# A change to a kernel

A Trainium2 kernel in raw Bass. Each change is traced through the code before it is run; then its result is given, and at the end why.

## The inputs

From the reference program:

~~~python
D_MODEL = 1024
BATCH = 1
SEQ = 512
DEPTH = 1
DEC_BATCH = 8
DEC_SEQ = 1
PAST_LEN = 512
PAGE_SIZE = 128
SSD_HEADS = 16
SSD_HEAD_DIM = 64
SSD_WIDTH = SSD_HEADS * SSD_HEAD_DIM
SSD_GROUPS = 2
SSD_STATE = 128
SSD_CONV = 4
SSD_CONV_DIM = SSD_WIDTH + 2 * SSD_GROUPS * SSD_STATE
SSD_CHUNK = 128
SC_WIDTH = 512
SC_CONV = 3
SB_HEADS = 8
SB_HEAD_DIM = 64
SB_WIDTH = SB_HEADS * SB_HEAD_DIM
SB_BLOCK = 128
SB_BIAS_INIT = -6.0
N_BRANCHES = 3
D_FF = 2816
EPS = 1e-6
IN_SPLITS = (N_BRANCHES * D_MODEL, SSD_WIDTH, SSD_CONV_DIM, SSD_HEADS,
             SC_WIDTH, SC_WIDTH, SC_WIDTH, SB_WIDTH, SB_WIDTH, SB_WIDTH)
IN_COLS = sum(IN_SPLITS)
kernel_name = "hybrid_ssd_shortconv_stickbreaking_macaron_step"
~~~

The reference program's inputs, by name, type and shape:

~~~text
x_prompt: float32 [1, 512, 1024]
x_sample: float32 [8, 1, 1024]
cache_sb_k: float32 [1, 40, 128, 8, 64]
cache_sb_v: float32 [1, 40, 128, 8, 64]
page_table: int32 [8, 4]
state_ssd: float32 [1, 8, 16, 64, 128]
state_ssd_conv: float32 [1, 8, 3, 1536]
state_sc_conv: float32 [1, 8, 2, 512]
ffn1_norm: float32 [1, 1024]
ffn1_w_gate: float32 [1, 1024, 2816]
ffn1_w_up: float32 [1, 1024, 2816]
ffn1_w_down: float32 [1, 2816, 1024]
mix_norm: float32 [1, 1024]
w_in: float32 [1, 1024, 8720]
gate_bias: float32 [1, 3072]
ssd_conv_w: float32 [1, 4, 1536]
ssd_conv_b: float32 [1, 1536]
ssd_dt_bias: float32 [1, 16]
ssd_a_log: float32 [1, 16]
ssd_d: float32 [1, 16]
ssd_norm: float32 [1, 1024]
sc_conv_w: float32 [1, 3, 512]
sb_q_norm: float32 [1, 64]
sb_k_norm: float32 [1, 64]
sb_logit_bias: float32 [1, 8]
w_proj_a: float32 [1, 1024, 1024]
w_proj_b: float32 [1, 512, 1024]
w_proj_c: float32 [1, 512, 1024]
w_out: float32 [1, 1024, 1024]
ffn2_norm: float32 [1, 1024]
ffn2_w_gate: float32 [1, 1024, 2816]
ffn2_w_up: float32 [1, 1024, 2816]
ffn2_w_down: float32 [1, 2816, 1024]
~~~

## The kernel

This version passes the check below. Parts that the changes do not touch are left out, as marked.

~~~python
from contextlib import ExitStack
import concourse.bass as bass
from concourse import mybir
F32 = mybir.dt.float32
F32R = mybir.dt.float32r
I32 = mybir.dt.int32
ALU = mybir.AluOpType
ACT = mybir.ActivationFunctionType
AX_X = mybir.AxisListType.X
ds = bass.ds
P = 128
D = 1024
NP = 512
NS = 8
T = NP + NS
HALF = T // 2
DT = D // P
# ... lines 18 to 20 left out
HD = 64
# ... lines 22 to 25 left out
SSD_T = SSD_HEADS * HD // P
GROUPS = 2
GT = SSD_T // GROUPS
CH = NP // P
# ... lines 30 to 45 left out
GATES = 3 * DT
G_PRE, G_K, G_V, G_POST = 4, NS, NS, 2
# ... lines 48 to 54 left out
U_DT, O_DT = U_FFN1B + 3 * DT, O_FFN1B + DT
U_ATT, O_ATT = U_DT + 1, O_DT + 1
# ... lines 57 to 65 left out
SCORE_AT = [0, 512, 1024, 896]
SCORE_W = [512, 384, 256, 128]
SCORES = 1280
SCORE_PARTS = (slice(896, SCORES), slice(0, 896))
# ... lines 70 to 73 left out
        self.sem, self.n = sem, n
    def now(self, i, k=0):
        return self.n * i + (self.n + k + 1)
    def before(self, i, k=0):
# ... lines 78 to 80 left out
        self.eng, self.sem, self.n, self.step = eng, sem, 0, 0
# ... lines 82 to 90 left out
def build(nc, ins, outs):
    ctx = ExitStack()
    with ctx:
        def sb(name, shape, dt=F32):
            return ctx.enter_context(nc.sbuf_tensor(name, shape, dt))
        def sem(name):
            return ctx.enter_context(nc.semaphore(name))
        ARENA = 128 * 1024
# ... lines 99 to 113 left out
        after = sb("after", [P, P])
# ... lines 115 to 128 left out
        ps = ctx.enter_context(nc.psum_tensor("ps", [P, 8, 512], F32))
# ... lines 130 to 144 left out
        part, _ = plan(ARENA - 4 * T * 40, ("part", [P, DT, T], F32))
# ... lines 146 to 151 left out
        zs, yb, yc, xb, qdec, dt_t, la_t, end_branch = plan(
# ... lines 153 to 155 left out
        qr, kr, vr, qh, kh, v_tok, zb, lg, spl, strict, spl_hi, spl_lo, _ = plan(
# ... lines 157 to 182 left out
        xd, xde, hin, ysq, gbuf, state_0, csb_1, csb_2, at_ = plan(
# ... lines 184 to 187 left out
        b_tok, cbb, scx, sctail, dt_end, at_ = plan(
# ... lines 189 to 225 left out
        acc_read = sem("acc_read")
# ... lines 227 to 245 left out
        def signal(name, n):
            signals.append(Signal(sem(name), n))
            return signals[-1]
# ... lines 249 to 259 left out
        sp_made = signal("sp_made", 4)
        sp_hi_ready = signal("sp_hi_ready", 4)
        sp_ready = signal("sp_ready", 4)
# ... lines 263 to 282 left out
        wd4_ready = signal("wd4_ready", 1)
# ... lines 284 to 286 left out
        pvd_done = signal("pvd_done", SLOTS)
# ... lines 288 to 312 left out
        conv_ready = signal("conv_ready", SLOTS)
        xs_ready = signal("xs_ready", SLOTS)
        xs_turned = signal("xs_turned", 2)
        xd_ready = signal("xd_ready", 2)
        states_ready = signal("states_ready", 2)
        hin_ready = signal("hin_ready", 2)
# ... lines 319 to 321 left out
        seg_ready = signal("seg_ready", 4)
        decay_ready = signal("decay_ready", 4)
        ecs_ready = signal("ecs_ready", 4)
        csc_ready = signal("csc_ready", 4)
        g_ready = signal("g_ready", 4)
        y_summed = signal("y_summed", 2)
        y_ready = signal("y_ready", 2)
# ... lines 329 to 334 stand in the diff
        late_written = [sem("late_written0"), sem("late_written1")]
        ysq_ready = sem("ysq_ready")
        ysum_ready = sem("ysum_ready")
# ... lines 338 to 356 left out
        def round_unit(u0, step, kt):
# ... lines 358 to 361 left out
            nc.scalar.activation(high(u0)[:, 0:kt, :], stage[:, s, 0:kt, :], ACT.Copy).then_inc(hi_ready, 1)
        def rest_unit(u0, step, kt):
            s = u0 % STAGES
            nc.vector.wait_ge(hi_ready, u0 + 1 + step)
            nc.vector.tensor_tensor(low(u0)[:, 0:kt, :], stage[:, s, 0:kt, :], high(u0)[:, 0:kt, :].bitcast(F32),
                                    ALU.subtract).then_inc(unit_split, 1)
        def multiply_unit(u0, step, o0, ostep, kt, rhs, start=True, stop=True, ready=None, span=None):
# ... lines 369 to 371 left out
            if begin == 0:
                if o0 == O_FFN1A + 3:
                    nc.tensor.wait_ge(rms_ready, 1)
                elif start and o0 != O_FFN1A + 2:
                    nc.tensor.wait_ge(acc_read, o0 + 1 + ostep)
                nc.tensor.wait_ge(unit_split, STAGES + u0 + 1 + step)
            for k in range(begin, end):
# ... lines 379 to 381 left out
                for n, (wt, v) in enumerate(((hi_w, hi), (hi_w, lo), (lo_w, hi))):
# ... lines 383 to 390 left out
        def take_gate(u0, o0, g, step=0):
            nc.vector.wait_ge(gate_kept[g % 2], 16 * (g // 2 + 1) + 8 * step)
            wait_unit(nc.vector, u0, step)
            nc.vector.tensor_tensor(halves(evac_buffer(g)[:, :]), acc(o0), halves(rstd[:, :]), ALU.mult
                                    ).then_inc(acc_read, 1)
# ... lines 396 to 399 left out
        def gates_stored(eng, count):
            for b in range(2):
                eng.wait_ge(gate_kept[b], 16 + 8 * count)
        def xg(k):
            return xg_hi[:, k, :], xg_lo[:, k, :]
        def wait_unit(dve, u0, step=0):
            dve.wait_ge(unit_done, SPLITS + u0 + 1 + step)
        def wait_output(eng, o0, step=0):
            eng.wait_ge(acc_read, 2 + o0 + 1 + step)
        def state_ap(dram, t):
            return dram[0, :, 2 * t:2 * t + 2].rearrange("b e p n -> (e p) b n")
        def turned_bank(t):
            return (4, 6)[t % 2]
# ... lines 413 to 422 left out
        def _(sp):
# ... lines 424 to 447 left out
            with sp.Fori(0, SB_T) as t:
                for j in range(8):
                    load_unit(U_ATT + j, 8 * t, w["w_in"][:, :, ds(t * w_in_step[j] + w_in_att[j], P)], DT)
                    if j == 5:
                        sp.wait_ge(qk_normed.sem, qk_normed.now(t, 1))
                        sp.dma_start(outs["k_t"][:, ds(t, 1), :], kh[:, :].unsqueeze(1)).then_inc(kv_written, 16)
                        sp.dma_start(outs["v_t"][:, ds(t, 1), :], vr[:, :].unsqueeze(1)).then_inc(kv_written, 16)
# ... lines 455 to 515 left out
            sp.dma_start(outs["ssd_conv_p"], xb[:, :, NP:NP + 3]).then_inc(out_written, 16)
            sp.dma_start(outs["ssd_conv_s"][:, :, 2, :], xb[:, :, 3 + NP:3 + T]).then_inc(out_written, 16)
# ... lines 518 to 520 left out
            for t in range(SSD_T):
# ... lines 522 to 524 left out
                sp.dma_start(outs["ssd_p"][:, P * t:P * t + P], hin[:, CH, :]).then_inc(hfin_written[0], 16)
# ... lines 526 to 552 left out
        def _(act):
# ... lines 554 to 565 left out
            def inverse_rms(n):
# ... lines 567 to 571 left out
                nc.scalar.activation(rstd[:, :], rstd[:, :], ACT.Exp, scale=-0.5).then_inc(rstd_ready, 1)
            def ffn_a(n, u_a, o_a):
                def turn(a, i):
                    for j in range(4):
# ... lines 576 to 588 left out
                        else:
                            nc.scalar.activation(hid_hi[:, ds(h, 1), :], prod[:, :].unsqueeze(1), ACT.Copy
# ... lines 591 to 611 left out
            round_unit(U_ATT, 0, DT)
            act.wait_ge(consts_set, CONSTS)
            nc.scalar.activation(ones_r[:, :], ones[:, :], ACT.Copy).then_inc(sums_rounded, 1)
            nc.scalar.activation(after_r[:, :], after[:, :], ACT.Copy).then_inc(sums_rounded, 1)
            inverse_rms(1)
            act.wait_ge(landed, 8 * 16)
            with act.Fori(0, SB_T) as t:
                link.loop(t, 2 + 2 * 2 * 2)
                up = 8 * t
                def rms_inverse(k, dst):
                    act.wait_ge(qk_summed.sem, qk_summed.now(t, k))
                    link(nc.scalar.activation(halves(dst), ps[:, 4 + 2 * k:6 + 2 * k, 0:HALF], ACT.Ln,
                                              bias=eps[:, 0:1], scale=1.0 / HD))
                    nc.scalar.activation(dst, dst, ACT.Exp, scale=-0.5).then_inc(qk_root.sem, 1)
                def softplus_log(e):
                    for n, part in enumerate(SCORE_PARTS):
                        act.wait_ge(z_biased.sem, z_biased.now(t, (2 + e, e)[n]))
                        link(nc.scalar.activation(lg[:, e, part], zb[:, e, part], ACT.Abs))
# ... lines 630 to 640 stand in the diff
                round_unit(U_ATT + 1, up, DT)
                round_unit(U_ATT + 2, up, DT)
                wait_output(act, O_ATT, up)
                act.wait_ge(qk_normed.sem, qk_normed.before(t, 1))
                nc.scalar.activation(sq[:, :], qr[:, :], ACT.Square).then_inc(qk_squared.sem, 1)
                round_unit(U_ATT + 3, up, DT)
                wait_output(act, O_ATT + 1, up)
                nc.scalar.activation(prod[:, :], kr[:, :], ACT.Square).then_inc(qk_squared.sem, 1)
                rms_inverse(0, sq[:, :])
                rms_inverse(1, prod[:, :])
# ... lines 651 to 662 stand in the diff
            def pass_gate(g, step=0, first=(U_GATE, O_GATE)):
                round_unit(first[0] + g + 1, step, DT)
                keep_gate(first[1] + g, g, step)
            def round_gate(g):
# ... lines 667 to 670 left out
            nc.scalar.activation(row_e, row_e, ACT.Exp, scale=-1.0).then_inc(prep_a, 1)
# ... lines 672 to 676 left out
            nc.scalar.activation(row_s, row_l, ACT.Exp, scale=-1.0).then_inc(inverse_ready, 1)
# ... lines 678 to 684 left out
            def silu_bc(g, part):
                for k in range(GROUPS):
                    act.wait_ge(bc_conved, GROUPS * g + k + 1)
                    nc.scalar.activation(part[:, k, :], part[:, k, :], ACT.Silu).then_inc(bc_silued, 1)
# ... lines 689 to 700 left out
            link(nc.scalar.activation(lgd[:, :, :, :], lgd[:, :, :, :], ACT.Exp, scale=-1.0))
# ... lines 702 to 704 left out
            nc.scalar.activation(to_end[:, :, :], to_end[:, :, :], ACT.Exp).then_inc(prep_a, 1)
# ... lines 706 to 713 left out
            def decays(t, e):
                h, slot = 2 * t + e, 2 * (t % 2) + e
                act.wait_ge(y_summed.sem, y_summed.now(0, t - 2))
                act.wait_ge(cs_landed[t % 3], 32 * (t // 3 + 1))
                row = csb[t % 3][:, e, :]
                for c in range(CH):
                    last = nc.scalar.activation(gbuf[:, slot, P * c:P * c + P], row[:, P * c:P * c + P],
                                                ACT.Relu, bias=cs_tok[:, c, h:h + 1], scale=-1.0)
                last.then_inc(seg_ready.sem, 1)
                act.wait_ge(seg_ready.sem, seg_ready.now(0, h))
# ... lines 724 to 729 stand in the diff
                nc.scalar.activation(prod[:, NP:T], scprev[:, it, 0, :], ACT.Copy, scale=sc_w[:, 0, it:it + 1]
                                     ).then_inc(first_tap, 1)
            for i in range(NS // SLOTS):
                def silu_x(b):
                    act.wait_ge(conv_ready.sem, conv_ready.now(i, b))
                    nc.scalar.activation(xb[:, ds(SLOTS * i + b, 1), 0:NP], (sq, sumsq)[b % 2][:, 0:NP].unsqueeze(1),
                                         ACT.Silu).then_inc(xs_ready.sem, 1)
                for b in range(SLOTS):
                    g, t = G0_V + b, ds(SLOTS * i + b, 1)
# ... lines 739 to 744 left out
                    nc.scalar.activation(zs[:, t, :], zs[:, t, :], ACT.Silu).then_inc(zs_ready, 1)
                silu_x(SLOTS - 1)
                keep_gate(O_GATE + G0_V + SLOTS - 1, G0_V + SLOTS - 1, SLOTS * i)
            def square_y(t):
                act.wait_ge(y_ready.sem, y_ready.now(0, t))
                if t >= 2:
                    act.wait_ge(ysum_ready, t - 1)
                nc.scalar.activation(ysq[:, t % 2, :], zs[:, t, 0:NP], ACT.Square).then_inc(ysq_ready, 1)
# ... lines 753 to 769 stand in the diff
                if t % 2 == 0:
                    round_unit(u + 2, 0, DT)
            def split_y(first, src, n, tiles):
                act.wait_ge(yprod_ready, n + 1)
                nc.scalar.activation(y_hi[:, first:first + tiles, :], src, ACT.Copy).then_inc(yhi_ready, 1)
            round_unit(U_POST + 1, 0, DT)
            act.preload_act_table(ACT.Sigmoid)
            split_y(8, yb[:, :, :], 0, 4)
            square_y(SSD_T - 1)
            round_unit(U_MERGE, 0, DT)
            keep_gate(O_POST, GATES - 2)
            split_y(12, yc[:, :, :], 1, 4)
            keep_gate(O_POST + 1, GATES - 1)
            assert G_POST == 2
# ... lines 784 to 790 left out
            for c in range(DT):
# ... lines 792 to 794 left out
                if c == 0:
                    act.preload_act_table_set("natural_log_exp_and_others")
                    for g in range(GROUPS):
                        act.wait_ge(ysum_spread, g + 1)
                        link(nc.scalar.activation(halves(ysum[:, g, :]), ps[:, 4 + 2 * g:6 + 2 * g, 0:HALF], ACT.Ln,
                                                  bias=eps[:, 0:1], scale=1.0 / (GT * P)))
                        nc.scalar.activation(ysum[:, g, :], ysum[:, g, :], ACT.Exp, scale=-0.5).then_inc(yroot_ready, 1)
                if c in (3, 6):
                    g = c // 3 - 1
                    split_y(GT * g, zs[:, GT * g:GT * g + GT, :], 2 + g, GT)
            for c in range(DT):
# ... lines 806 to 808 left out
                nc.scalar.activation(m_hi[:, c, :], (prod, silu)[c % 2][:, :], ACT.Copy).then_inc(m_hi_ready, 1)
# ... lines 810 to 815 left out
        def _(dve):
            link = Chain(dve, dve_step)
            dve.sem_inc(unit_split, STAGES)
            dve.sem_inc(acc_read, 2)
# ... lines 820 to 822 left out
            nc.vector.memset(blocks[0:HD, 0:HD], 1.0)
            nc.vector.memset(blocks[HD:P, HD:P], 1.0).then_inc(consts_set, 1)
# ... lines 825 to 833 left out
            def scaled(dst, o):
                return nc.vector.tensor_tensor(dst, acc(o), halves(rstd[:, :]), ALU.mult)
            def ffn_a(n, u_a, o_a):
                def turn(a, i):
                    for j in range(4):
# ... lines 839 to 847 left out
                        if j % 2 == 0:
                            wait_unit(dve, u, 4 * i)
                            scaled(halves(silu[:, :]), o).then_inc(acc_read, 1)
                        else:
# ... lines 852 to 854 left out
                            nc.vector.tensor_tensor(halves(prod[:, :]), acc(o), halves(silu[:, :]), ALU.mult
                                                    ).then_inc(acc_read, 1)
# ... lines 857 to 865 left out
            def add_to_x(c, o, factor, n):
                nc.vector.scalar_tensor_tensor(halves(x[:, c, :]), acc(o), factor, halves(x[:, c, :]),
                                               ALU.mult, ALU.add).then_inc(acc_read, 1)
# ... lines 869 to 895 left out
            rest_unit(U_ATT, 0, DT)
# ... lines 897 to 899 left out
            link(nc.vector.tensor_scalar(qk_g[:, 0:1], qk_g[:, 0:1], HD ** -0.5, None, ALU.mult))
            wait_unit(dve, U_DT)
            dve.wait_ge(x_saved, 16 * DT)
            nc.vector.tensor_tensor(halves(dt_t[:, :]), acc(O_DT)[0:SSD_HEADS], halves(rstd[0:SSD_HEADS, :]), ALU.mult
                                    ).then_inc(acc_read, 1)
            nc.vector.memset(xb[:, :, 0:3], 0.0)
            link(nc.vector.tensor_tensor(strict[:, :], upto[:, :], ident[:, :], ALU.subtract))
            with dve.Fori(0, SB_T) as t:
                link.loop(t, 2 * 3 + 1)
                up = 8 * t
                def take(j, dst):
                    rest_unit(U_ATT + j + 1, up, DT)
                    wait_unit(dve, U_ATT + j, up)
                    scaled(dst, O_ATT + j).then_inc(acc_read, 1)
                def take_z(j):
                    take(3 + j, zs[:, ds(2 * t + j, 1), :].rearrange("p o (a b) -> p (o a) b", a=2))
                def take_x(j):
                    take(5 + j, xb[:, ds(3 * t + j, 1), 3:3 + T].rearrange("p o (a b) -> p (o a) b", a=2))
                def bias_z(part):
                    dve.wait_ge(scored.sem, scored.now(t, part))
                    for e in range(2):
                        bias = sb_bias[:, ds(2 * t + e, 1)]
                        if part == 0:
# ... lines 923 to 928 left out
                def mask_diagonal(buf, part):
                    if part == 0:
# ... lines 931 to 933 left out
                    return nc.vector.tensor_tensor(tiles, tiles, strict[:, :].unsqueeze(1).broadcast_to([P, 2, P]),
                                                   ALU.mult)
                def softplus(e):
                    for n, part in enumerate(SCORE_PARTS):
                        dve.wait_ge(log_ready.sem, log_ready.now(t, 2 * e + n))
# ... lines 939 to 948 stand in the diff
                    dve.wait_ge(tail_summed.sem, tail_summed.now(t, e))
                    nc.vector.tensor_tensor(zb[:, e, :], zb[:, e, :], flat[:, 2048:2048 + SCORES], ALU.subtract
                                            ).then_inc(tail_taken.sem, 1)
                def mask_weights(e):
                    dve.wait_ge(w_exped.sem, w_exped.now(t, e))
                    mask_diagonal(zb[:, e, :], 0)
                    mask_diagonal(zb[:, e, :], 1).then_inc(w_ready.sem, 1)
# ... lines 956 to 959 left out
                for k, (raw, hat, inv) in enumerate(((qr, qh, sq), (kr, kh, prod))):
                    dve.wait_ge(qk_root.sem, qk_root.now(t, k))
                    nc.vector.scalar_tensor_tensor(hat[:, :], raw[:, :], qk_g[:, k:k + 1], inv[:, :], ALU.mult,
# ... lines 963 to 996 stand in the diff
            dve.wait_ge(q_turned, 1)
            nc.vector.tensor_copy(q_row[:, :], ps[0:SB_T * NS, 4, 0:P]).then_inc(q_row_ready, 1)
            dve.wait_ge(qk_normed.sem, qk_normed.now(SB_T - 1, 1))
            def pass_gate(g, step=0, first=(U_GATE, O_GATE)):
                rest_unit(first[0] + g + 1, step, DT)
                take_gate(first[0] + g, first[1] + g, g, step)
            def conv(dst, t):
                link(nc.vector.tensor_scalar(dst, xb[:, t, 0:NP], conv_w[:, 0, t:t + 1], conv_w[:, 4, t:t + 1],
                                             ALU.mult, ALU.add))
                for k in range(1, 4):
                    last = nc.vector.scalar_tensor_tensor(dst, xb[:, t, k:k + NP], conv_w[:, k, t:t + 1], dst,
                                                          ALU.mult, ALU.add)
                    if k < 3:
                        link(last)
                return last
            R = SSD_HEADS
            nc.vector.tensor_scalar(dt_t[:, :], dt_t[:, :], ssd_rows[:, 0:1], None, ALU.add).then_inc(prep_d, 1)
            rest_unit(U_GATE + 1, 0, DT)
# ... lines 1015 to 1017 left out
            nc.vector.scalar_tensor_tensor(la_t[:, :], row_s, -1.0, row_e, ALU.add, ALU.subtract).then_inc(s_used, 1)
            take_gate(U_GATE, O_GATE, 0)
            rest_unit(U_GATE + 2, 0, DT)
# ... lines 1021 to 1023 left out
            link(nc.vector.tensor_tensor(row_l, row_l, la_t[:, :], ALU.subtract))
# ... lines 1025 to 1029 left out
            rest_unit(U_GATE + 3, 0, DT)
            take_gate(U_GATE + 2, O_GATE + 2, 2)
            rest_unit(U_GATE + 4, 0, DT)
            take_gate(U_GATE + 3, O_GATE + 3, 3)
            with dve.Fori(0, NS // SLOTS) as i:
                for b in range(SLOTS):
                    pass_gate(G_PRE + b, SLOTS * i)
                    dve.wait_ge(kq_ready.sem, kq_ready.now(i, b))
                    nc.vector.tensor_reduce(zd[:, :, ds(SLOTS * i + b, 1), :].rearrange("p g o h -> p (g o) h"),
                                            pages[:, b, :, :].rearrange("p g (h d) -> p g h d", d=HD), AX_X, ALU.add
                                            ).then_inc(pages_used.sem, 1)
            dve.wait_ge(pages_used.sem, pages_used.now(NS // SLOTS - 1, SLOTS - 1))
            nc.vector.tensor_tensor(zd[:, :, :, :].rearrange("p g b h -> p (g b) h"),
                                    zd[:, :, :, :].rearrange("p g b h -> p (g b) h"),
                                    sb_bias[:, :].unsqueeze(1).broadcast_to([P, PAGES * NS, SB_HEADS]), ALU.add
# ... lines 1045 to 1057 left out
            nc.vector.tensor_tensor(to_end[:, :, :], ps[:, 7, 0:CH * R].rearrange(tok, c=CH), cs_tok[:, :, :],
                                    ALU.subtract).then_inc(prep_d, 1)
# ... lines 1060 to 1062 left out
            nc.vector.tensor_tensor(zd[:, :, :, :], zd[:, :, :, :],
                                    ps[:, 6, 0:PAGES * NS * SB_HEADS].rearrange("p (g b h) -> p g b h", g=PAGES, b=NS),
                                    ALU.subtract).then_inc(wd_raw, 1)
# ... lines 1066 to 1077 left out
            for i in range(NS // SLOTS):
                dve.wait_ge(wd_ready, 1)
                nc.vector.tensor_copy(wd4[:, :, :].rearrange("p g (b h) -> p g b h", b=SLOTS),
                                      zd[:, :, ds(SLOTS * i, SLOTS), :]).then_inc(wd4_ready.sem, 1)
                for b in range(SLOTS):
                    g = G0_V + b
                    rest_unit(U_GATE + g + 1, SLOTS * i, DT)
                    if i and b == 3:
                        for k in range(GROUPS):
                            dve.wait_ge(cb_made, k + 1)
                            chunks = "p (c l) -> p c l"
                            nc.vector.tensor_tensor(cb[:, k, :].rearrange(chunks, c=CH),
                                                    ps[:, (6, 4)[k], :].rearrange(chunks, c=CH),
                                                    upto[:, :].unsqueeze(1).broadcast_to([P, CH, P]), ALU.mult
                                                    ).then_inc(cb_ready, 1)
                    t = ds(SLOTS * i + b, 1)
                    conved = (sq, sumsq)[b % 2][:, 0:NP].unsqueeze(1)
# ... lines 1095 to 1098 left out
                    link(nc.vector.tensor_scalar(conved, xb[:, t, 0:NP], conv_w[:, 0, t], conv_w[:, 4, t], ALU.mult,
                                                 ALU.add))
                    for k in range(1, 4):
                        tap_ = nc.vector.scalar_tensor_tensor(conved, xb[:, t, k:k + NP], conv_w[:, k, t], conved,
# ... lines 1103 to 1109 left out
                    if i and b == 0:
                        dve.wait_ge(bc_summed, 1)
                        dve.wait_ge(xdd_ready, 1)
                        for k in range(GROUPS):
                            tiles = slice(GT * k, GT * k + GT)
                            nc.vector.tensor_tensor(ybase[:, tiles, :], xdd[:, tiles, :],
                                                    ps[:, 6, 256 + NS * k:256 + NS * k + NS].unsqueeze(1).broadcast_to(
# ... lines 1117 to 1123 left out
                dve.wait_ge(pvd_done.sem, pvd_done.now(i, SLOTS - 1))
                nc.vector.tensor_tensor(own_v[:, ds(i, 1), :], ps[:, 7:8, :],
                                        own[:, :, :].rearrange("p h d -> p (h d)").unsqueeze(1), ALU.mult
                                        ).then_inc(own_v_ready, 1)
# ... lines 1128 to 1158 stand in the diff
                            hin[:, c + 1, cols], hin[:, c, cols], ch_dec[:, c, 2 * t + e:2 * t + e + 1],
                            ps[:, 5, P * c + HD * e:P * c + HD * e + HD], ALU.mult, ALU.add)
                last.then_inc(hin_ready.sem, 1)
            def head(t, e):
# ... lines 1163 to 1170 left out
            def tile_y(t):
                x_t = x_tile(t)
                dve.wait_ge(y_summed.sem, y_summed.now(0, t))
                link(nc.vector.scalar_tensor_tensor(x_t, x_t, ssd_cols[:, 0, t:t + 1], ps[:, 7, :], ALU.mult, ALU.add))
                nc.vector.tensor_tensor(zs[:, t, 0:NP], zs[:, t, 0:NP], x_t, ALU.mult).then_inc(y_ready.sem, 1)
# ... lines 1176 to 1180 left out
            def sample_y():
# ... lines 1182 to 1184 left out
                link(nc.vector.tensor_tensor(skip, skip, ssd_cols[:, 0, :].unsqueeze(2).broadcast_to([P, SSD_T, NS]),
# ... lines 1186 to 1189 left out
                sampled = zs[:, :, NP:T]
# ... lines 1191 to 1195 left out
            def sc_unit(it, j):
                u, o = U_SSD + 3 * it + j, O_SSD + 3 * it + j
                wait_unit(dve, u)
                if j == 0:
                    nc.vector.tensor_tensor(halves(silu[:, :]), acc(o), halves(rstd_2), ALU.mult).then_inc(acc_read, 1)
                    wait_output(dve, o)
                elif j == 1:
                    nc.vector.tensor_tensor(halves(scx[:, 2:2 + T]), acc(o), halves(silu[:, :]), ALU.mult
                                            ).then_inc(acc_read, 1)
                    wait_output(dve, o)
                    nc.vector.tensor_copy(sctail[:, it, :], scx[:, NP:2 + T]).then_inc(sc_tail_copied, 1)
                else:
                    nc.vector.tensor_tensor(halves(yb[:, it, :]), acc(o), halves(prod[:, :]), ALU.mult
                                            ).then_inc(acc_read, 1)
# ... lines 1210 to 1218 left out
            for t in range(SSD_T):
# ... lines 1220 to 1223 left out
                if t % 2 == 0:
                    if t:
                        sc_unit(it - 1, 2)
                    rest_unit(u + 1, 0, DT)
                if t == 0:
                    dve.wait_ge(v_summed, 1)
                    nc.vector.tensor_copy(yc[:, :, NP:T].rearrange("p t (i b) -> p t i b", i=NS // SLOTS),
                                          ps[:, 5, 0:SB_T * NS].rearrange("p (i t b) -> p t i b", i=NS // SLOTS, t=SB_T)
                                          ).then_inc(yc_sampled, 1)
                    nc.vector.memset(scx[:, 0:2], 0.0)
                tile_states(t)
                if t % 2:
                    sc_unit(it, 1)
# ... lines 1237 to 1242 stand in the diff
                    tile_xd(t + 1)
                if t % 2:
                    sc_conv(it)
                state_c(t)
                if t % 2 == 0:
                    rest_unit(u + 2, 0, DT)
            tile_y(SSD_T - 1)
            sc_unit(SC_T - 1, 2)
            def low_y(first, src, n, tiles):
                dve.wait_ge(yhi_ready, n + 1)
                nc.vector.tensor_tensor(y_lo[:, first:first + tiles, :], src,
                                        y_hi[:, first:first + tiles, :].bitcast(F32), ALU.subtract).then_inc(y_split, 1)
            dve.wait_ge(hfin_written[0], 16 * SSD_T)
            nc.vector.drain().then_inc(yprod_ready, 1)
            rest_unit(U_POST + 1, 0, DT)
            low_y(8, yb[:, :, :], 0, 4)
            sample_y()
            take_gate(U_POST, O_POST, GATES - 2)
            branches_stored(dve)
            nc.vector.drain().then_inc(yprod_ready, 1)
            rest_unit(U_MERGE, 0, DT)
            low_y(12, yc[:, :, :], 1, 4)
            take_gate(U_POST + 1, O_POST + 1, GATES - 1)
            for c in range(DT):
                rest_unit(U_MERGE + c + 1, 0, DT)
                if c == 0:
                    gates_stored(dve, GATES)
                if c in (5, 6):
                    dve.wait_ge(yprod_ready, c - 2)
                for n, (done, dst) in enumerate(((b_done, part[:, c, :]), (unit_done, silu[:, :]))):
                    dve.wait_ge(gate_open, 2 * c + n + 1)
                    dve.wait_ge(done, c + 1 if n == 0 else SPLITS + U_MERGE + c + 1)
                    nc.vector.tensor_tensor(halves(dst), acc(O_MERGE + n), halves(gates[:, (2 * c + n) % GATE_SLOTS, :]),
                                            ALU.mult).then_inc(acc_read, 1)
                wait_output(dve, O_MERGE + 2 * c + 1)
                link(nc.vector.tensor_tensor(part[:, c, :], part[:, c, :], silu[:, :], ALU.add))
                if c in (1, 2, 4, 5):
# ... lines 1280 to 1282 left out
                    for t in range(first, first + GT // 2):
                        last = nc.vector.scalar_tensor_tensor(zs[:, t, :], zs[:, t, :], ssd_cols[:, 1, t:t + 1],
                                                              ysum[:, g, :], ALU.mult, ALU.mult)
                    if c % 3 == 2:
                        last.then_inc(yprod_ready, 1)
                if c in (3, 6):
                    g = c // 3 - 1
                    low_y(GT * g, zs[:, GT * g:GT * g + GT, :], 2 + g, GT)
            for c in range(DT):
                total = (prod, silu)[c % 2]
                rest_unit(U_MERGE_A + c + 1, 0, DT)
# ... lines 1294 to 1297 left out
                nc.vector.tensor_tensor(halves(total[:, :]), acc(O_MERGE_A + c),
                                        halves(gates[:, (2 * DT + c) % GATE_SLOTS, :]), ALU.mult).then_inc(acc_read, 1)
# ... lines 1300 to 1313 left out
        def _(pool):
# ... lines 1315 to 1352 left out
            with pool.Fori(0, NS // SLOTS) as i:
                for b in range(SLOTS):
# ... lines 1355 to 1358 left out
                    for half in (tiles[:, 0:PAGES // 2], tiles[:, PAGES // 2:PAGES]):
                        last = nc.gpsimd.tensor_tensor(half, half, query.unsqueeze(1).broadcast_to(pair), ALU.mult)
                    last.then_inc(kq_ready.sem, 1)
# ... lines 1362 to 1366 left out
            nc.gpsimd.affine_select(out=e2, in_=e2, compare_op=ALU.is_ge, fill=0.0, base=HD - 1,
                                    pattern=[[-1, SSD_T * P]], channel_multiplier=HD).then_inc(expand_set, 1)
            link(nc.gpsimd.memset(own[:, :, :], 0.0))
            link(nc.gpsimd.memset(token_rows[:, :], 0.0))
            for b in range(SLOTS):
# ... lines 1372 to 1374 left out
                last = nc.gpsimd.memset(token_rows[rows, b:b + 1], 1.0)
            last.then_inc(own_set, 1)
# ... lines 1377 to 1401 left out
            for t in range(SSD_T):
                if t < SSD_T - 3:
                    pool.wait_ge(y_summed.sem, y_summed.now(0, t))
# ... lines 1405 to 1449 left out
        def _(pe):
# ... lines 1451 to 1494 left out
            with pe.Fori(0, SB_T) as t:
# ... lines 1496 to 1518 left out
                def tails(e):
                    if e:
                        pe.wait_ge(tail_taken.sem, tail_taken.now(t, 0))
                    for j in reversed(range(CH)):
                        if j in (3, 1):
                            pe.wait_ge(sp_ready.sem, sp_ready.now(t, 2 * e + (j == 1)))
                        at = SCORE_AT[j]
# ... lines 1526 to 1557 left out
                wait_output(pe, O_ATT + 2, 8 * t)
# ... lines 1559 to 1649 left out
                                     ).then_inc(bc_summed, 1)
            def turn(t):
                pe.wait_ge(xs_ready.sem, xs_ready.now(t // SLOTS, t % SLOTS))
                if t < 2:
# ... lines 1654 to 1659 stand in the diff
                mm.then_inc(xs_turned.sem, 1)
            def dense(begin, end):
                for n in range(begin // DT, (end + DT - 1) // DT):
                    multiply_unit(U_SSD + n, 0, O_SSD + n, 0, DT, xg,
                                  span=(max(begin - DT * n, 0), min(end - DT * n, DT)))
            for t in range(SSD_T):
                dense(12 * t, 12 * t + 4)
                if t == 0:
                    turn(0)
                    pe.wait_ge(b_tok_ready, GROUPS)
                    pe.wait_ge(own_v_ready, NS // SLOTS)
                    for i in range(NS // SLOTS):
                        for k in range(SB_T):
                            mm = nc.tensor.matmul(ps[:, 5, SLOTS * (SB_T * i + k):SLOTS * (SB_T * i + k + 1)],
# ... lines 1674 to 1680 stand in the diff
                for c in range(CH):
                    mm = nc.tensor.matmul(ps[:, 5, P * c:P * c + P], b_tok[:, t // GT, c, :], xde[:, c, :], start=True,
                                          stop=True)
                mm.then_inc(states_ready.sem, 1)
                if t < SSD_T - 1:
                    turn(t + 1)
                dense(12 * t + (4 if t else 8), 12 * t + 12)
# ... lines 1688 to 1693 stand in the diff
                    cols = slice(P * c, P * c + P)
                    for e in range(2):
                        rows = slice(HD * e, HD * e + HD)
                        nc.tensor.matmul(ps[rows, 7, cols], xd[:, t % 2, c, rows], gbuf[:, 2 * (t % 2) + e, cols],
                                         start=True, stop=False)
                    for e in range(2):
                        rows = slice(HD * e, HD * e + HD)
                        mm = nc.tensor.matmul(ps[rows, 7, cols], hin[:, c, rows], csb[t % 3][:, e, cols],
                                              start=False, stop=True)
                mm.then_inc(y_summed.sem, 1)
            for g in range(GATES - G_POST, GATES):
                gate(g, first=(U_POST - (GATES - G_POST), O_POST - (GATES - G_POST)))
# ... lines 1706 to 1712 left out
            with pe.Fori(0, DT // 2) as i:
                for c in range(2):
# ... lines 1715 to 1717 left out
                    for n in range(2):
                        pe.wait_ge(y_split, n + 1)
                        pe.wait_ge(acc_read, o + n + 1 + 4 * i)
                        for k in range(4):
                            for m, (wt, v) in enumerate(((w_hi, y_hi), (w_hi, y_lo), (w_lo, y_hi))):
# ... lines 1723 to 1785 left out
~~~

## The check

Each version is built for the chip and then run in the instruction-level simulator with its race detector on. The run must end, and the outputs must be finite and agree with the reference within bounds. A version can fail by a data race, a semaphore race, a deadlock, NaN or inf, wrong values, a read of memory that it has not written, or a refusal by the build. The simulator fills memory that was never written with NaN and refuses most reads of bytes that still belong to an earlier tile.

## Change 1, to the kernel above

~~~diff
--- before.py
+++ after.py
@@ -329,6 +329,9 @@
         state_landed = [sem("state_landed0"), sem("state_landed1")]
         state_used = signal("state_used", 2)
         first_tap = sem("first_tap")
+        dt_end_made = sem("dt_end_made")
+        xde_ready = signal("xde_ready", 2)
+        first_state = sem("first_state")
         sample_summed = sem("sample_summed")
         late_landed = [sem("late_landed0"), sem("late_landed1")]
         late_b_landed = sem("late_b_landed")
@@ -630,11 +633,10 @@
                         link(nc.scalar.activation(lg[:, e, part], lg[:, e, part], ACT.Exp, scale=-1.0))
                         nc.scalar.activation(lg[:, e, part], lg[:, e, part], ACT.Ln, bias=one[:, 0:1]
                                              ).then_inc(log_ready.sem, 1)
-                def softplus_high(e):
-                    for n, part in enumerate(SCORE_PARTS):
-                        act.wait_ge(sp_made.sem, sp_made.now(t, 2 * e + n))
-                        nc.scalar.activation(spl_hi[:, e, part], spl[:, e, part], ACT.Copy
-                                             ).then_inc(sp_hi_ready.sem, 1)
+                def softplus_high(e, n):
+                    part = SCORE_PARTS[n]
+                    act.wait_ge(sp_made.sem, sp_made.now(t, 2 * e + n))
+                    nc.scalar.activation(spl_hi[:, e, part], spl[:, e, part], ACT.Copy).then_inc(sp_hi_ready.sem, 1)
                 def weights(e):
                     act.wait_ge(tail_taken.sem, tail_taken.now(t, e))
                     nc.scalar.activation(zb[:, e, :], zb[:, e, :], ACT.Exp).then_inc(w_exped.sem, 1)
@@ -651,12 +653,14 @@
                 round_unit(U_ATT + 4, up, DT)
                 round_unit(U_ATT + 5, up, DT)
                 softplus_log(0)
-                softplus_high(0)
+                softplus_high(0, 0)
                 round_unit(U_ATT + 6, up, DT)
+                softplus_high(0, 1)
                 softplus_log(1)
-                softplus_high(1)
+                weights(0)
+                softplus_high(1, 0)
+                softplus_high(1, 1)
                 round_unit(U_ATT + 7, up, DT)
-                weights(0)
                 round_unit(U_ATT + 8, up, DT)
                 weights(1)
             link.end(SB_T)
@@ -724,6 +728,20 @@
                 nc.scalar.activation(row, row, ACT.Exp).then_inc(ecs_ready.sem, 1)
                 nc.scalar.activation(gbuf[:, slot, :], gbuf[:, slot, :], ACT.Exp, scale=-1.0
                                      ).then_inc(decay_ready.sem, 1)
+            def weigh_states(t):
+                act.wait_ge(xs_turned.sem, xs_turned.now(0, t))
+                act.wait_ge(dt_end_made, 1)
+                act.wait_ge(states_ready.sem, states_ready.now(0, t - 1))
+                for c in range(CH):
+                    for e in range(2):
+                        at = P * c + HD * e
+                        last = nc.scalar.activation(xde[:, c, HD * e:HD * e + HD], ps[:, turned_bank(t), at:at + HD],
+                                                    ACT.Copy, scale=dt_end[:, c, 2 * t + e:2 * t + e + 1])
+                last.then_inc(xde_ready.sem, 1)
+            def copy_state(t):
+                act.wait_ge(states_ready.sem, states_ready.now(0, t))
+                act.wait_ge(y_summed.sem, y_summed.now(0, t - 1))
+                nc.scalar.activation(hin[:, 1, :], ps[:, 5, 0:P], ACT.Copy).then_inc(first_state, 1)
             def conv_tap(it):
                 wait_output(act, O_SSD + 3 * it + 1)
                 nc.scalar.activation(prod[:, 0:NP], scx[:, 0:NP], ACT.Copy, scale=sc_w[:, 0, it:it + 1])
@@ -753,17 +771,20 @@
             act.wait_ge(pvd_done.sem, pvd_done.now(NS // SLOTS - 1, SLOTS - 1))
             act.wait_ge(prep_d, 7)
             round_unit(U_SSD + 1, 0, DT)
+            weigh_states(0)
             decays(0, 0)
             decays(0, 1)
             for t in range(SSD_T):
                 it, u = t // 2, U_SSD + 3 * (t // 2)
                 if t:
                     round_unit(u + (1, 3)[t % 2], 0, DT)
+                copy_state(t)
                 if t < SSD_T - 1:
                     decays(t + 1, 0)
                 if t % 2:
                     conv_tap(it)
                 if t < SSD_T - 1:
+                    weigh_states(t + 1)
                     decays(t + 1, 1)
                 if t:
                     square_y(t - 1)
@@ -939,10 +960,12 @@
                         link(nc.vector.scalar_tensor_tensor(spl[:, e, part], zb[:, e, part], 0.0, lg[:, e, part],
                                                             ALU.max, ALU.add))
                         mask_diagonal(spl[:, e, :], n).then_inc(sp_made.sem, 1)
-                    for n, part in enumerate(SCORE_PARTS):
-                        dve.wait_ge(sp_hi_ready.sem, sp_hi_ready.now(t, 2 * e + n))
-                        nc.vector.tensor_tensor(spl_lo[:, e, part], spl[:, e, part], spl_hi[:, e, part].bitcast(F32),
-                                                ALU.subtract).then_inc(sp_ready.sem, 1)
+                def softplus_low(e, n):
+                    part = SCORE_PARTS[n]
+                    dve.wait_ge(sp_hi_ready.sem, sp_hi_ready.now(t, 2 * e + n))
+                    nc.vector.tensor_tensor(spl_lo[:, e, part], spl[:, e, part], spl_hi[:, e, part].bitcast(F32),
+                                            ALU.subtract).then_inc(sp_ready.sem, 1)
+                def log_beta(e):
                     link(nc.vector.scalar_tensor_tensor(zb[:, e, :], zb[:, e, :], 0.0, lg[:, e, :], ALU.min,
                                                         ALU.subtract))
                 def take_tail(e):
@@ -963,34 +986,35 @@
                                                    ALU.mult).then_inc(qk_normed.sem, 1)
                 dve.wait_ge(qk_normed.sem, qk_normed.now(t, 0))
                 link(nc.vector.tensor_copy(qdec[:, ds(t, 1), :], qh[:, NP:T].unsqueeze(1)))
+                def take_rest(j, dst):
+                    wait_unit(dve, U_ATT + j, up)
+                    scaled(dst.rearrange("p o (a b) -> p (o a) b", a=2), O_ATT + j).then_inc(acc_read, 1)
                 take_z(0)
                 bias_z(0)
                 rest_unit(U_ATT + 5, up, DT)
                 bias_z(1)
                 softplus(0)
-                wait_unit(dve, U_ATT + 4, up)
-                scaled(zs[:, ds(2 * t + 1, 1), :].rearrange("p o (a b) -> p (o a) b", a=2), O_ATT + 4
-                       ).then_inc(acc_read, 1)
+                softplus_low(0, 0)
+                rest_unit(U_ATT + 6, up, DT)
+                softplus_low(0, 1)
+                log_beta(0)
+                take_rest(4, zs[:, ds(2 * t + 1, 1), :])
                 dve.wait_ge(v_turned.sem, v_turned.now(t))
                 nc.vector.tensor_copy(v_tok[:, :, :], ps[:, 7, :].rearrange("p (c d) -> p c d", c=CH)
                                       ).then_inc(v_tok_ready.sem, 1)
-                rest_unit(U_ATT + 6, up, DT)
+                take_tail(0)
                 softplus(1)
-                wait_unit(dve, U_ATT + 5, up)
-                scaled(xb[:, ds(3 * t, 1), 3:3 + T].rearrange("p o (a b) -> p (o a) b", a=2), O_ATT + 5
-                       ).then_inc(acc_read, 1)
+                softplus_low(1, 0)
+                softplus_low(1, 1)
+                mask_weights(0)
+                take_rest(5, xb[:, ds(3 * t, 1), 3:3 + T])
                 rest_unit(U_ATT + 7, up, DT)
-                take_tail(0)
-                mask_weights(0)
-                wait_unit(dve, U_ATT + 6, up)
-                scaled(xb[:, ds(3 * t + 1, 1), 3:3 + T].rearrange("p o (a b) -> p (o a) b", a=2), O_ATT + 6
-                       ).then_inc(acc_read, 1)
+                log_beta(1)
+                take_rest(6, xb[:, ds(3 * t + 1, 1), 3:3 + T])
                 take_tail(1)
                 rest_unit(U_ATT + 8, up, DT)
                 mask_weights(1)
-                wait_unit(dve, U_ATT + 7, up)
-                scaled(xb[:, ds(3 * t + 2, 1), 3:3 + T].rearrange("p o (a b) -> p (o a) b", a=2), O_ATT + 7
-                       ).then_inc(acc_read, 1)
+                take_rest(7, xb[:, ds(3 * t + 2, 1), 3:3 + T])
                 dve.wait_ge(pv_done.sem, pv_done.now(t, 1))
                 nc.vector.tensor_copy(yc[:, ds(t, 1), 0:NP], ps[:, 7:8, :]).then_inc(yc_ready.sem, 1)
             link.end(SB_T)
@@ -1128,31 +1152,27 @@
                 dve.wait_ge(own_v_ready, i + 1)
             dve.wait_ge(pvd_done.sem, pvd_done.now(NS // SLOTS - 1, SLOTS - 1))
             dve.wait_ge(prep_a, 6)
-            link(nc.vector.tensor_tensor(dt_end[:, :, :], dt_tok[:, :, :], to_end[:, :, :], ALU.mult))
+            nc.vector.tensor_tensor(dt_end[:, :, :], dt_tok[:, :, :], to_end[:, :, :], ALU.mult).then_inc(dt_end_made, 1)
             dve.wait_ge(xs_ready.sem, xs_ready.now(NS // SLOTS - 1, SLOTS - 1))
             def tile_xd(t):
                 dve.wait_ge(xs_turned.sem, xs_turned.now(0, t))
                 turned = ps[:, turned_bank(t), :].rearrange("p (c h d) -> p c h d", c=CH, h=2)
                 nc.vector.tensor_tensor(xd[:, t % 2, :, :].rearrange("p c (h d) -> p c h d", h=2), turned,
                                         dt_tok[:, :, 2 * t:2 * t + 2].unsqueeze(3).broadcast_to([P, CH, 2, HD]),
-                                        ALU.mult)
-                dve.wait_ge(states_ready.sem, states_ready.now(0, t - 1))
-                nc.vector.tensor_tensor(xde[:, :, :].rearrange("p c (h d) -> p c h d", h=2), turned,
-                                        dt_end[:, :, 2 * t:2 * t + 2].unsqueeze(3).broadcast_to([P, CH, 2, HD]),
                                         ALU.mult).then_inc(xd_ready.sem, 1)
             tile_xd(0)
             nc.vector.memset(hin[:, 0, :], 0.0)
-            gates_stored(dve, GATES - G_POST)
             dve.wait_ge(zs_ready, SSD_T)
             rstd_2 = sumsq[:, :]
             link(nc.vector.tensor_tensor(rstd_2, rstd[:, :], rstd[:, :], ALU.mult))
             def tile_states(t):
                 dve.wait_ge(states_ready.sem, states_ready.now(0, t))
+                dve.wait_ge(first_state, t + 1)
                 if t:
                     dve.wait_ge(hfin_written[0], 16 * t)
-                last = nc.vector.tensor_copy(hin[:, 1, :], ps[:, 5, 0:P])
                 for c in range(1, CH):
-                    link(last)
+                    if c > 1:
+                        link(last)
                     for e in range(2):
                         cols = slice(HD * e, HD * e + HD)
                         last = nc.vector.scalar_tensor_tensor(
@@ -1237,6 +1257,8 @@
                     rest_unit(u + 3, 0, DT)
                 head(t, 0)
                 head(t, 1)
+                if t == 0:
+                    gates_stored(dve, GATES - G_POST)
                 if t % 2 == 0:
                     sc_unit(it, 0)
                 if t < SSD_T - 1:
@@ -1654,6 +1676,7 @@
                     pe.wait_ge(cb_ready, (2, 1)[t])
                 else:
                     pe.wait_ge(xd_ready.sem, xd_ready.now(0, t - 2))
+                    pe.wait_ge(xde_ready.sem, xde_ready.now(0, t - 2))
                 for c in range(CH):
                     mm = nc.tensor.transpose(ps[:, turned_bank(t), P * c:P * c + P], x_tile(t)[:, P * c:P * c + P],
                                              ident[:, :])
@@ -1674,7 +1697,7 @@
                                                   own_v[:, i, P * k:P * k + P], token_rows[:, :], start=True, stop=True)
                     mm.then_inc(v_summed, 1)
                     dense(4, 8)
-                pe.wait_ge(xd_ready.sem, xd_ready.now(0, t))
+                pe.wait_ge(xde_ready.sem, xde_ready.now(0, t))
                 pe.wait_ge(hin_ready.sem, hin_ready.now(0, t - 1))
                 if t == 0:
                     pe.wait_ge(yc_sampled, 1)
@@ -1688,6 +1711,7 @@
                 for e in range(2):
                     pe.wait_ge(g_ready.sem, g_ready.now(0, 2 * t + e))
                     pe.wait_ge(csc_ready.sem, csc_ready.now(0, 2 * t + e))
+                pe.wait_ge(xd_ready.sem, xd_ready.now(0, t))
                 pe.wait_ge(hin_ready.sem, hin_ready.now(0, t))
                 pe.wait_ge(y_ready.sem, y_ready.now(0, t - 1))
                 for c in range(CH):
~~~

### Trace

1. The hunks in order.
 - Semaphores: new `dt_end_made`, `xde_ready` (signal, n=2), `first_state`.
 - ACT attention: `softplus_high(e)` becomes `softplus_high(e, n)`; `weights(0)` moves up before `softplus_high(1, 0)`.
 - ACT SSD: new `weigh_states` (PSUM bank 4 or 6 to `xde`) and `copy_state` (bank 5 to `hin[:, 1, :]`), with calls in the prologue and the t loop.
 - DVE attention: `softplus` is split into `softplus`, `softplus_low`, `log_beta`; `take_tail(0)`, `mask_weights(0)` and the takes are reordered.
 - DVE SSD: `dt_end` signals instead of linking; `tile_xd` loses its `xde` half; `tile_states` loses its copy; `gates_stored` moves behind `head(0, 1)`.
 - PE: `turn` also waits `xde_ready`; the state matmul waits `xde_ready`; the y matmul waits `xd_ready`.

2. Signal counts. `now(0, k)` is `n + k + 1`. `xde_ready.now(0, t)` is t+3 over a start of 2: the state matmul of t=0 waits 3, t=7 waits 10. `weigh_states` runs for 0 in the prologue and t+1 for t=0..6, so 8 increments, reaching 10. `turn(2)` waits `now(0, 0)` = 3, `turn(7)` waits 8. `first_state` gets one per t, and DVE waits t+1. The code that gives signals their start is left out; `xde_ready` is made through the same `signal`, which appends it to `signals`.

3. Chain counts. ACT: `link.loop(t, 2 + 2*2*2)` is 10; two links in `rms_inverse` calls and four per `softplus_log`, twice, give 10. DVE: `2*3+1` is 7; `softplus` links twice per head, `log_beta` once per head, `qdec` once: 7. Both agree.

4. Attention data, head 0. `softplus(0)` writes `spl`, increments `sp_made`; `softplus_high(0, 0)` waits it and writes `spl_hi`; `softplus_low(0, 0)` waits `sp_hi_ready` and writes `spl_lo`. `log_beta(0)` rewrites `zb[:, 0]` after ACT's reads of it, which `log_ready` has closed. It is linked, so `take_tail(0)` reads finished values. `weights(0)` waits `tail_taken`, `mask_weights(0)` waits `w_exped`. For head 1, `log_beta(1)` comes after `mask_weights(0)` and before `take_tail(1)`. `lg[:, 1]` is untouched between. Data order holds.

5. Can ACT and DVE block each other there? ACT: `softplus_log(1)`, `weights(0)`, `softplus_high(1, 0)`. DVE: `take_tail(0)`, `softplus(1)`, lows, `mask_weights(0)`. `weights(0)` needs `take_tail(0)`, which precedes `softplus(1)`. `softplus_high(1, 0)` needs `softplus(1)`, which needs `log_ready` 2 and 3, given before `weights(0)`. `rest_unit(U_ATT + 6)` needs the ACT round placed after `softplus_high(0, 0)`, which needs only `sp_made`. No cycle between these two.

6. PE joins the ring: `take_tail(0)` now precedes `take_rest(5)` and `rest_unit(U_ATT + 7)`. Unit 7 must therefore not stand before `tails(0)` on PE. Also `softplus_high(0, 1)` follows the round of unit 6, so `tails(0)` must not precede the units whose buffers that round reuses. The PE order is left out and is unchanged; nothing printed puts unit 7 ahead of `tails(0)`. This remains a residual risk, not a finding.

7. `xde` lifetime. Writer: `weigh_states(t)` on ACT, after `states_ready.now(0, t - 1)`, so PE has finished with tile t-1. For t=0 that count is 2, met at the start. Reader: the state matmul, after `xde_ready.now(0, t)`. `dt_end` is written by DVE and awaited through `dt_end_made`. That increment also carries DVE's earlier waits (`pvd_done`, `prep_a`), so earlier use of the space is ordered as before.

8. Legality. The new activation reads PSUM, writes SBUF, uses `ACT.Copy` with a `[P, 1]` scale, as `conv_tap` does. The Trainium skill's page on ScalarE allows per-partition pointer operands for scale. The slice `2 * t + e` reaches 15 of 16 heads; `at + HD` reaches 512. Both in bounds.

9. Bank 4 or 6: who overwrites it? `turn(t)` for t>=2 waits both `xd_ready` and `xde_ready` of t-2, so both readers are finished. Both readers wait `xs_turned.now(0, t)`. Nothing orders `tile_xd(t)` against `weigh_states(t)`: ACT and DVE may read one bank at once. The Trainium skill's page "PSUM" says that on silicon such a pair collides, reads against reads included. Is it a fault in the check? The check names accesses to the same memory that nothing orders, with bank conflicts among them; two plain reads carry no hazard of values, but a detector that models the silicon rule would refuse them. This stays the chief risk.

10. `xd`. `tile_xd(t+1)` writes slot (t+1)%2, last read by y(t-1). It waits `xs_turned(t+1)`, whose transposes follow y(t-1) on PE, where matmuls complete in program order. The y matmul waits `xd_ready.now(0, t)`, so the removal before the state matmul is made good.

11. `hin[:, 1]` and bank 5. `copy_state(t)` waits `states_ready(t)` and `y_summed(t-1)`, so PE has finished reading the old slot; DVE's reads of it ended before `hin_ready(t-1)`, on which y(t-1) waited. `tile_states(t)` waits `first_state` t+1 before reading slot 1, so ACT and DVE do not read bank 5 together. Loop: c=1 needs no link, c=2 and c=3 link the previous `last`. State matmuls of t+1 wait `hin_ready(t)`, which lies behind ACT's read too. Slot 4 still waits `hfin_written`.

12. `gates_stored` moved. Between the old and new places at t=0: the `yc` copy, the `scx` memset, `tile_states(0)`, `head(0, *)`. None writes `silu` or `prod` in a printed line; `sc_unit(0, 0)`, which writes `silu`, comes after. `evac_buffer` is left out. `conv_tap(0)` writes `prod` at t=1, after `sc_unit(0, 1)`, so after the wait as well.

13. SSD progress. t=0: `weigh_states(0)` needs `turn(0)`, which needs `xs_ready` and `cb_ready`, both earlier. PE then does states(0); `copy_state(0)` follows; DVE `tile_states(0)` follows. t=1: states(1) needs `weigh_states(1)`, issued by ACT in t=0 after PE's `turn(1)`, which follows states(0). `conv_tap(0)` at t=1 needs `sc_unit(0, 1)`, after `tile_states(1)`, after `copy_state(1)`, earlier on ACT. `decays(2, 0)` needs y(0), which needs `xd_ready(0)`, `hin_ready(0)` and the heads of tile 0. t=7: only `copy_state(7)` and `square_y(6)` remain. No cycle.

14. Weighing. Counts, lifetimes and printed waits all close. The riskiest new access is ACT's read in `weigh_states` beside DVE's in `tile_xd`; the overwrite is closed by `pe.wait_ge(xde_ready.sem, xde_ready.now(0, t - 2))`, while read against read in a bank stays unordered. As neither alters the bytes, the likelier outcome is a pass, with a bank conflict as the main alternative and the unseen PE order second.

Verdict before the run: it passes the check (chance of passing: 64 in 100).

### Result

The version failed with a data race.

~~~text
PsumBankConflict: PSUM bank conflict (core 0): Activation READ(ps) and the earlier DVE READ(ps) both use PSUM bank 4, partitions 0-31, and nothing orders them: the earlier instruction is DVE instruction #525 and engine Activation is only synchronized with DVE instructions through #524.
Prior Instruction I-3753 : DVE TensorTensor wait:S[xs_turned]>=3 out=[dt.float32@xd_108_set:[[1024, 128], [1, 512]]] in=[dt.float32@ps_set+2048:[[4096, 128], [1, 512]], dt.float32@dt_tok_93_set:[[64, 128], [16, 4], [1, 2], [0, 64]]] op=AluOpType.mult  update:S[xd_ready]++1
Current Instruction I-2283 : ACT Activation wait:S[states_ready]>=2 out=[dt.float32@xde_109_set:[[512, 128], [1, 64]]] in=[dt.float32@ps_set+2048:[[4096, 128], [1, 64]], 0, dt.float32@dt_end_120_set:[[64, 128], [1, 1]], 0] func=ActivationFunctionType.Copy 
~~~

## Trying a fix

Step 9 found it: `xs_turned` >= 3 marks `tile_xd(0)` on DVE, #525, and `states_ready` >= 2 marks `weigh_states(0)` on Activation, both reading bank 4. A wait for `xde_ready` in `tile_xd` orders every pair without delaying the state matmuls.

~~~diff
--- before.py
+++ after.py
@@ -1157,4 +1157,5 @@
             def tile_xd(t):
                 dve.wait_ge(xs_turned.sem, xs_turned.now(0, t))
+                dve.wait_ge(xde_ready.sem, xde_ready.now(0, t))
                 turned = ps[:, turned_bank(t), :].rearrange("p (c h d) -> p c h d", c=CH, h=2)
                 nc.vector.tensor_tensor(xd[:, t % 2, :, :].rearrange("p c (h d) -> p c h d", h=2), turned,
~~~

The eight increments of `xde_ready` reach 3 to 10, and each `tile_xd(t)` waits t + 3, so ACT's reads end first. For tile t + 1, ACT needs `conv_tap(it)` at odd t, whose `sc_unit(it, 1)` stands earlier on DVE, and `decays(t + 1, 0)`, which needs y(t-1), already behind `first_state`. No printed wait closes a cycle. The left-out PE attention order and the moved `gates_stored` could still hide a second fault. Chance of passing: 80 in 100.

The patched version passed the check.

The run confirms that ordering the two reads removes the conflict; the version was not run on a chip. The one added line cures the fault. It gives up a free order between `xd` and `xde`. "without delaying the state matmuls" is too strong: the matmul of t also waits `hin_ready.now(0, t - 1)`, which DVE signals behind the held `tile_xd(t - 1)`. An ACT wait for `xd_ready` in `weigh_states` would order the same pairs the other way round.

## Why change 1 failed

The rule is in the Trainium skill's PSUM page: two engines may not access one bank and quadrant at once, reads included. Before the change both reads were DVE instructions in `tile_xd`, on one strict FIFO engine. A chip would be exposed too: the page reports ScalarE-read with VectorE-read raising the error in 20 of 20 executes of its overlapping streams, with colliding readers mostly getting wrong data.

The trace in hindsight. Step 9 reached the exact pair: "Nothing orders `tile_xd(t)` against `weigh_states(t)`". It then discounted it with "two plain reads carry no hazard of values", and step 14 rested the pass on "neither alters the bytes". The first contradicts the PSUM page that step 9 itself cites. The second is true, but a collision of two reads spoils what is read and not what the bank holds, so it gives no ground for a pass. The check's failure list also covers data races, and the result counts this bank conflict as one. Step 9's statement that the check names bank conflicts is not borne out by the printed check.

The printed code settled the matter. The multiply that carries `dt_end_made` is issued before `tile_xd(0)`, and no printed ACT wait in `weigh_states` covers the `xd` multiply. The closing line quoted in step 14, PE's `xde_ready` wait, guards only the later overwrite.

The residual doubt in step 6 about PE's order in attention was no second fault under this check: the patched version leaves that code alone and passes.

Two smaller slips did not decide the run. Step 13 says that at t=7 only `copy_state(7)` and `square_y(6)` remain, but ACT also runs `round_unit(u + 3, 0, DT)` and `conv_tap(3)` there. Step 12's list leaves out the `rstd_2` multiply and `rest_unit(u + 1, 0, DT)`, neither of which names `silu` or `prod` as its output.

To carry over. When a change leaves two engines accessing the same quadrant of one PSUM bank, as when one of two reads moves from DVE to ACT, look for a wait or a chain of waits that orders the two accesses, reads included. A shared wait on the producer alone does not order two readers.
